# A change to a kernel

A Trainium2 kernel in raw Bass. Each change is traced through the code before it is run; then its result is given, and at the end why.

## The inputs

From the reference program:

~~~python
D_MODEL = 1024
BATCH = 1
SEQ = 1024
DEPTH = 2
GRID_W = 64
CTX_LEN = 256
MLA_HEADS = 8
MLA_NOPE = 64
MLA_ROPE = 32
MLA_V = 64
MLA_QK = MLA_NOPE + MLA_ROPE
MLA_WIDTH = MLA_HEADS * MLA_V
Q_RANK = 256
KV_RANK = 128
SC_WIDTH = 256
SC_K = 3
CF_WIDTH = 256
CF_K = 31
D_MIX = MLA_WIDTH + SC_WIDTH + CF_WIDTH
IN_SPLITS = (Q_RANK, KV_RANK, MLA_ROPE, MLA_WIDTH, SC_WIDTH, SC_WIDTH, SC_WIDTH, SC_WIDTH, 2 * CF_WIDTH, CF_WIDTH)
D_IN = Q_RANK + KV_RANK + MLA_ROPE + MLA_WIDTH + 4 * SC_WIDTH + 3 * CF_WIDTH
ROPE_THETA = 10000.0
Q_BLOCK = 128
EPS = 1e-6
LN_EPS = 1e-5
DEPTH_2 = 1
N_BRANCH = 3
BRANCH_WIDTH = 512
SSM_HEADS = 8
SSM_HEAD_DIM = 64
SSM_INNER = 512
SSM_GROUPS = 2
SSM_STATE = 128
SSM_CONV = 4
SSD_CHUNK = 128
SSM_XBC = SSM_INNER + 2 * SSM_GROUPS * SSM_STATE
SB_HEADS = 4
SB_HEAD_DIM = 128
SB_INNER = 512
SB_BLOCK = 128
GDN_HEADS = 4
GDN_HEAD_DIM = 128
GDN_INNER = 512
GDN_CONV = 4
GDN_CHUNK = 64
MOE_GROUPS = 4
EXPERTS_PER_GROUP = 8
N_EXPERTS = 32
def setup_inputs(seed=0):
    out = dict(first_inputs(seed))
    for name, value in second_inputs(seed + 1).items():
        if name != "x":
            out[name + "_2"] = value
    return out
def setup_inputs(seed=0):
    import zlib
    import numpy as np
    out = dict(_drawn_inputs(seed))
    spreads = {}
    factors = {'ctx': 4.997,
     'q_norm_w': 8.0,
     'kv_norm_w': 8.0,
     'q_head_norm_w': 8.0,
     'k_head_norm_w': 8.0,
     'cf_conv_b': 7.451,
     'cf_ln_w': 8.0,
     'cf_ln_b': 8.0,
     'cf_pw_b': 7.261,
     'b_ada_2': 3.131,
     'norm_mix_2': 8.0,
     'norm_ffn_2': 6.846,
     'ssm_conv_b_2': 33.77,
     'ssm_d_2': 64.0,
     'ssm_norm_2': 8.0,
     'sb_q_norm_2': 8.0,
     'sb_k_norm_2': 8.0,
     'gdn_a_log_2': 2.676,
     'gdn_norm_2': 8.0,
     'b_group_2': 25.211,
     'b_router_2': 8.0}
    for name, (base, spread) in spreads.items():
        noise = np.random.default_rng([zlib.crc32(name.encode()), seed]).standard_normal(out[name].shape)
        drawn = base * np.exp(spread * noise) if base else spread * noise
        out[name] = jnp.asarray(drawn.astype(out[name].dtype))
    for name, factor in factors.items():
        out[name] = (out[name] * factor).astype(out[name].dtype)
    return out
~~~

## The kernel

This version passes the check below. Parts that the changes do not touch are left out, as marked.

~~~python
import collections
from contextlib import ExitStack, contextmanager
import numpy as np
import concourse.bass as bass
from concourse import mybir
ALU = mybir.AluOpType
ACT = mybir.ActivationFunctionType
AX = mybir.AxisListType
F32 = mybir.dt.float32
F32R = mybir.dt.float32r
P = 128
D = 1024
# ... lines 13 to 130 left out
def all_ones(k):
    return k.ones[:, :].unsqueeze(1).broadcast_to([P, DK, P])
# ... lines 133 to 157 left out
def norm_steps(nc, k, s, norm, ring, tiles):
# ... lines 159 to 165 left out
        for i, (t0, w, _) in enumerate(blocks):
            sp.dma_start(k.kept[:, :, t0:t0 + w], k.x[:, :, t0:t0 + w]).then_inc(kept_in[i], 16)
    def sums(pe, i, j):
        n, (t0, w, _) = i * DK + j, blocks[i]
        if i >= 2 and j == 0:
            pe.wait_ge(s.logged, i - 1)
        if summed is not None:
            if j == 0:
                nc.tensor.matmul(ps[i % 2][:, 0:w], k.ones[:, :], summed[:, t0:t0 + w], start=True, stop=True)\
# ... lines 175 to 177 left out
        nc.tensor.matmul(ps[i % 2][:, 0:w], k.ones[:, :], sq[n % 4][:, 0:w], start=j == 0, stop=j == DK - 1)\
# ... lines 179 to 223 left out
    def vector(dve):
# ... lines 225 to 227 left out
        nc.vector.tensor_tensor(factor[:, :, :], factor[:, :, :],
                                col(k, norm.weight, 0, DK).unsqueeze(2).broadcast_to([P, DK, 2]), ALU.mult).then_inc(s.factored, 1)
# ... lines 230 to 467 left out
def conv_branches(nc, k, l, w_in, cf_pw, blocks, u, sc, ring, norm):
# ... lines 469 to 475 left out
    with ExitStack() as es:
# ... lines 477 to 518 left out
        with ExitStack() as es2, stage(nc, names) as s, nc.Block() as block:
# ... lines 520 to 542 left out
            def _(pe):
                for b in range(nb):
                    for c in range(2):
                        last = nc.tensor.matmul(mean[b][:, 0:w_ids[b]], k.ones[:, :], zb(c, b), start=c == 0, stop=c == 1)
                    last.then_inc(s.summed, 1)
                for b in range(nb):
                    pe.wait_ge(s.squared, 2 * (b + 1))
                    for c in range(2):
                        last = nc.tensor.matmul(var[b][:, 0:w_ids[b]], k.ones[:, :], sq(c, b),
# ... lines 552 to 606 left out
        t0, w, _ = blocks[b]
        return nc.scalar.activation(cq[:, c, t0:t0 + w], ps, ACT.Copy)
    def evac_kv(p, c, b, ps, slot):
        t0, w, _ = blocks[b]
# ... lines 611 to 615 left out
def attention(nc, k, a, l, last, cq, ckv, kr, ahead):
# ... lines 617 to 635 left out
    for kind, _, _ in made:
# ... lines 637 to 664 left out
    with ExitStack() as es, stage(nc, names) as s, nc.Block() as block:
# ... lines 666 to 679 left out
        S = [es.enter_context(psum(nc, f"scores{i}", [P, 512], F32)) for i in range(2)]
# ... lines 681 to 706 left out
        def _(pool):
# ... lines 708 to 713 left out
            one = k.ones[QK:QK + 1, 0:1].broadcast_to([1, T1])
# ... lines 715 to 721 left out
        def _(pe):
# ... lines 723 to 746 left out
            def sum_squares(g, i):
# ... lines 748 to 751 left out
                nc.tensor.matmul(J[0:QK, 3, 0:w], k.ones[0:QK, 0:QK], squares_of(i), start=True, stop=True)\
# ... lines 753 to 822 left out
            def sum_latent(i):
# ... lines 824 to 828 left out
                for c in range(len(chunks)):
                    m = nc.tensor.matmul(S[i % 2][:, 0:w], k.ones[:, :], lat_sq[i % 2][:, 512 * c:512 * c + w],
# ... lines 831 to 1097 left out
def project_residual(nc, k, name, w, src, src_r, blocks, mod, gate_at, kept, sums=None, ahead=None):
# ... lines 1099 to 1104 left out
    with ExitStack() as es, stage(nc, names) as s, nc.Block() as block:
# ... lines 1106 to 1154 left out
        def _(pe):
            if sums:
                for n in range(conds * n_chunks):
                    last = nc.tensor.matmul(sum_ps[:, n:n + 1], acc[:, n * P:(n + 1) * P], k.ones[:, 0:1],
# ... lines 1159 to 1245 left out
def opening(nc, k, a, ring, summed):
    sources = [(a.ctx[0], 0), (a.x[0], CTX)]
    tiles = [(ap[i * P:(i + 1) * P, :], t0 + i * P) for ap, t0 in sources for i in range(ap.shape[0] // P)]
    rows, _ = vector_rows(a)
# ... lines 1250 to 1258 left out
    with ExitStack() as es, stage(nc, names) as s, nc.Block() as block:
# ... lines 1260 to 1273 left out
        def _(pool):
            nc.gpsimd.memset(raw[:, :, :], 0.0).then_inc(s.cleared, 1)
            nc.gpsimd.memset(k.ones[:, :], 1.0).then_inc(s.cleared, 1)
# ... lines 1277 to 1447 left out
def over_heads(m, n):
    return m.unsqueeze(1).broadcast_to([P, n, P])
def over_tokens(c, n, w):
    return c.unsqueeze(2).broadcast_to([P, n, w])
def delta_inputs(nc, k, a, v, ring, summed):
# ... lines 1453 to 1460 left out
    with ExitStack() as es, stage(nc, names) as s, nc.Block() as block:
# ... lines 1462 to 1504 left out
        def _(pe):
# ... lines 1506 to 1509 left out
            def sum_squares(m):
# ... lines 1511 to 1513 left out
                for b in range(2):
                    last = nc.tensor.matmul(sums[m % 2][:, b, :], k.ones[:, :], sq[:, m % 2, 512 * b:512 * (b + 1)],
# ... lines 1516 to 1608 left out
        def _(dve):
# ... lines 1610 to 1642 left out
            step(nc.vector.tensor_tensor(x[:, :, :], turned[:, :, 0:DECAYS],
                                         bias[:, :].unsqueeze(1).broadcast_to([P, NT2, DECAYS]), ALU.add))
# ... lines 1645 to 1647 left out
            step(nc.vector.scalar_tensor_tensor(k.decay[:, :, :], x[:, :, :], -1.0,
                                                rate[:, :].unsqueeze(1).broadcast_to([P, NT2, DECAYS]),
                                                ALU.mult, ALU.mult))
def delta_prepare(nc, k, v, d):
# ... lines 1652 to 1655 left out
    with ExitStack() as es, stage(nc, names) as s, nc.Block() as block:
# ... lines 1657 to 1671 left out
        def _(sp):
            sp.wait_ge(s.cleared, 1)
            for image in (d.image0, d.image1):
                rows = image.rearrange("n (a b) -> (n a) b", b=512).rearrange("(g p) b -> p g b", p=P)
                sp.dma_start(rows, zero[:, :].unsqueeze(1).broadcast_to([P, rows.shape[1], 512])).then_inc(s.zeroed, 16)
# ... lines 1677 to 1688 left out
        def _(pe):
            def row(out, src, i, sem):
                nc.tensor.matmul(out[:, :, :].rearrange("p h t -> p (h t)"), k.ones[:, :],
# ... lines 1692 to 1800 left out
def invert_blocks(nc, d):
    def program(block, s, walk, prime):
        @block.vector
        def _(dve):
# ... lines 1805 to 1810 left out
            for t in range(1, SUB):
                terms = t2[:, 0:t * t].rearrange("p (s u) -> p s u", u=t)
                col_ = n[:, 0:t, t:t + 1].rearrange("p u o -> p o u").broadcast_to([P, t, t])
# ... lines 1814 to 2055 left out
def stick_breaking(nc, k, a):
# ... lines 2057 to 2087 left out
        here = slice(512 * (m % 2), 512 * (m % 2) + 512)
        return k.y[:, m // 2, here], k.y[:, 8 + m // 2, here]
    with ExitStack() as es, stage(nc, names) as s, nc.Block() as block:
# ... lines 2091 to 2100 left out
        bank = [es.enter_context(psum(nc, f"sbb{i}", [P, 512], F32)) for i in range(8)]
# ... lines 2102 to 2144 left out
        def _(pe):
# ... lines 2146 to 2166 left out
            def norm_sum(p):
# ... lines 2168 to 2174 left out
                nc.tensor.matmul(norm_out(p)[:, :], k.ones[:, :], sq[p % 2][:, :], start=True, stop=True).then_inc(s.summed, 1)
# ... lines 2176 to 2211 left out
            def delta_sum(m):
                pe.wait_ge(s.d_squared, m + 1)
                pe.wait_ge(s.logged, 5 + m)
                nc.tensor.matmul(norm_bank[:, :], k.ones[:, :], d_sq[:, :], start=True, stop=True).then_inc(s.d_summed, 1)
# ... lines 2216 to 2421 left out
def scan_and_merge(nc, k, a, xbc_rows, merged_rows):
# ... lines 2423 to 2436 left out
    with ExitStack() as es:
# ... lines 2438 to 2441 left out
        with ExitStack() as es2, stage(nc, names) as s, nc.Block() as block:
# ... lines 2443 to 2524 left out
            def _(pool):
                nc.gpsimd.memset(st[:, :, :], 0.0).then_inc(s.state_set, 1)
                for n in range(NS):
# ... lines 2528 to 2531 left out
                    nc.gpsimd.tensor_tensor(hi[:, u, :, :], w[:, u, :, :], over_heads(k.ones[:, :], DK + BK), ALU.mult)\
# ... lines 2533 to 2537 left out
            def _(pe):
                def state_free(c):
# ... lines 2540 to 2545 left out
                    for i in range(2):
                        nc.tensor.matmul(row_bank[i][:, :], k.ones[:, :], ua[:, 4 * i:4 * i + 4, :].rearrange("p h t -> p (h t)"),
# ... lines 2548 to 2588 left out
                def norm_sums(c):
                    pe.wait_ge(s.squared, c + 1)
                    for g in range(G):
                        for j in range(2):
                            m = nc.tensor.matmul(norm_ps[:, g, :], k.ones[:, :], sq[:, 2 * g + j, :], start=j == 0, stop=j == 1)
# ... lines 2594 to 2688 left out
            def _(dve):
# ... lines 2690 to 2701 left out
                def decay_parts(c):
# ... lines 2703 to 2731 left out
                    V.tensor_tensor(xdec[:, :, :], xdt[:, :, :], seg[:, :, P - 1:P].broadcast_to([P, H, HD]), ALU.mult)\
# ... lines 2733 to 2747 left out
                def next_state(c):
# ... lines 2749 to 2752 left out
                    V.tensor_tensor(st[:, :, :], st[:, :, :], ea[:, :, P - 1:P].broadcast_to([P, H, HD]), ALU.mult).then_inc(s.state_scaled, 1)
# ... lines 2754 to 2808 left out
def ffn_route(nc, k, a, r, mod, shift_at, scale_at):
    T, G, E, NB = NT2, N_GROUPS, PER_GROUP, N_BLOCKS
    CH = 2 * T
    names = ("loaded factored weighted spread0 spread1 kept0 kept1 turned squared rooted rowed shifted stored const_made "
             "raw_made raw_kept logits_made dve_step act_step rounded onehot_ready ranks_made places_ready table_made")
    with ExitStack() as es, stage(nc, names) as s, nc.Block() as block:
# ... lines 2815 to 2836 left out
        both = sb("both", [P, T, N_EXPERTS], F32R)
# ... lines 2838 to 2843 left out
        place = sb("places", [P, 2, CH])
        value = sb("slot_values", [P, 2, 2, T])
        cmp = sb("block_cmp", [P, SPARE, N_EXPERTS])
        bef = sb("block_f", [P, LOOPED + 1])
        here = es.enter_context(psum(nc, "route_ps", [P, 8, 512], F32))
        raw_ps = here[0:ROUTES, 0:2, :]
        x_ps = [here[:, 2 + 2 * u:4 + 2 * u, :].rearrange("p a b -> p (a b)") for u in range(2)]
        f_ps, s_ps = here[:, 6:8, :].rearrange("p a b -> p (a b)"), here[:, 0:2, :].rearrange("p a b -> p (a b)")
        lg_ps = here[:, 6, 0:T * ROUTES].rearrange("p (t n) -> p t n", t=T)
        const_ps = here[:, 7, 0:ROUTES]
        rank_ps = here[:, 2, 0:T * N_EXPERTS].rearrange("p (t n) -> p t n", t=T)
        cnt_ps = here[:, 3, 0:N_EXPERTS]
        table_ps = here[:, 4, 0:2 * NB].rearrange("p (c b) -> p c b", c=2)
        rows = k.h[:, :, :].rearrange("p a b -> p (a b)")[:, 0:T * D].rearrange("p (t d) -> p t d", d=D)
        shift = mod[:, shift_at:shift_at + DK, 0:1]
        def row(start, n, at, reps):
            v = iotas[:, start:start + n]
            return v.unsqueeze(1).broadcast_to([P, reps, n]) if at else v
        @block.sync
        def _(sp):
            loads = [(w[:, :, 0:G], a.w_group_2[0].rearrange("(k p) n -> p k n", p=P)),
                     (w[:, :, G:ROUTES], a.w_router_2[0].rearrange("(k p) n -> p k n", p=P)),
                     (bias[:, 0:G], a.b_group_2[0].partition_broadcast(P)),
                     (bias[:, G:ROUTES], a.b_router_2[0].partition_broadcast(P)),
                     (iotas[:, :], a.iotas)]
            for dst, src in loads:
                sp.dma_start(dst, src).then_inc(s.loaded, 16)
            for u in range(2):
                for dst, src, sem in ((r.wg[u], a.w_gate_2, r.gate_in[u]), (r.wu[u], a.w_up_2, r.up_in[u])):
                    sp.dma_start(dst[:, :, :], src[0, u].rearrange("(k p) n -> p k n", p=P)).then_inc(sem, 16)
            for t in range(T):
                sp.wait_ge(s.shifted, t + 1)
                sp.dma_start(r.rows[t * P:(t + 1) * P, :], rows[:, t, :]).then_inc(s.stored, 16)
            sp.wait_ge(s.stored, 16 * T)
            for u in range(2):
                sp.dma_start(r.wd[u], a.w_down_2[0, u].rearrange("(k p) n -> p k n", p=P)).then_inc(r.down_in[u], 16)
        @block.gpsimd
        def _(pool):
            nc.gpsimd.memset(r.idx[:, NB:NB + 1, :], 2 * SEQ).then_inc(r.pad_set, 1)
            for u in range(2):
                nc.gpsimd.memset(r.xb[u][:, :], 0.0).then_inc(r.pad_set, 1)
            for t in range(T):
                if t == 0:
                    pool.wait_ge(s.kept1, 1)
                pool.wait_ge(s.rowed, t + 1)
                nc.gpsimd.tensor_tensor(rows[:, t, :], rows[:, t, :], s_rows[:, :], ALU.add).then_inc(s.shifted, 1)
        @block.tensor
        def _(pe):
            def turn_tile(t):
                if t >= 2:
                    pe.wait_ge(s.rowed, t - 1)
                for j in range(DK):
                    m = nc.tensor.transpose(x_ps[t % 2][:, j * P:(j + 1) * P], k.x[:, j, CTX + t * P:CTX + (t + 1) * P],
                                            k.ident)
                m.then_inc(s.turned, 1)
            def raw_logits(j):
                for b in range(2):
                    m = nc.tensor.matmul(raw_ps[:, b, :], fw[:, j, :], k.x[:, j, CTX + 512 * b:CTX + 512 * (b + 1)],
                                         start=j == 0, stop=j == DK - 1)
                m.then_inc(s.raw_made, 1)
            turn_tile(0)
            turn_tile(1)
            for j in range(DK):
                m = nc.tensor.transpose(s_ps[:, j * P:(j + 1) * P], shift[:, j, :].broadcast_to([P, P]), k.ident)
            m.then_inc(s.spread1, 1)
            pe.wait_ge(s.factored, 1)
            for j in range(DK):
                m = nc.tensor.transpose(f_ps[:, j * P:(j + 1) * P], factor[:, j:j + 1].broadcast_to([P, P]), k.ident)
            m.then_inc(s.spread0, 1)
            pe.wait_ge(s.kept1, 1)
            pe.wait_ge(s.weighted, 1)
            for j in range(DK):
                raw_logits(j)
                if j + 2 < T:
                    turn_tile(j + 2)
            pe.wait_ge(s.kept0, 1)
            for j in range(DK):
                m = nc.tensor.matmul(const_ps, shift[:, j, :].broadcast_to([P, P]), w[:, j, :], start=j == 0, stop=j == DK - 1)
            m.then_inc(s.const_made, 1)
            pe.wait_ge(s.raw_kept, 1)
# ... lines 2924 to 2929 stand in the diff
            for d in range(1, T):
                nc.tensor.matmul(rank_ps[:, d:T, :], ones_r[:, :], both[:, 0:T - d, :], start=False, stop=d == T - 1)
# ... lines 2932 to 2942 stand in the diff
            nc.scalar.preload_act_table_set(LN_EXP)
            nc.scalar.activation(before_r[:, :], k.mats[:, BEFORE, :], ACT.Copy).then_inc(s.rounded, 1)
            nc.scalar.activation(ones_r[:, :], k.ones[:, :], ACT.Copy).then_inc(s.rounded, 1)
            act.wait_ge(s.spread1, 1)
            nc.scalar.activation(s_rows[:, :], s_ps, ACT.Copy).then_inc(s.kept1, 1)
            act.wait_ge(s.spread0, 1)
            nc.scalar.activation(f_rows[:, :], f_ps, ACT.Copy).then_inc(s.kept0, 1)
            for t in range(T):
                act.wait_ge(s.turned, t + 1)
                nc.scalar.activation(lane_f[:, 0:DK, :].rearrange("p a b -> p (a b)"), x_ps[t % 2], ACT.Square,
                                     accum_out=ss[:, t:t + 1]).then_inc(s.squared, 1)
                act.wait_ge(s.squared, t + 1)
                step(nc.scalar.activation(ss[:, t:t + 1], ss[:, t:t + 1], ACT.Ln, bias=k.eps, scale=1.0 / D))
                nc.scalar.activation(rt[:, t:t + 1], ss[:, t:t + 1], ACT.Exp, scale=-0.5).then_inc(s.rooted, 1)
            act.wait_ge(s.raw_made, DK)
            nc.scalar.activation(raw[:, :], raw_ps.rearrange("p a b -> p (a b)"), ACT.Copy).then_inc(s.raw_kept, 1)
            act.wait_ge(s.dve_step, DVE_EXP0)
            step(nc.scalar.activation(ge[:, :, :], ge[:, :, :], ACT.Exp))
            act.wait_ge(s.dve_step, DVE_EXP1)
            step(nc.scalar.activation(m2[:, :], m2[:, :], ACT.Exp))
        @block.vector
        def _(dve):
            step = Chain(dve, s.dve_step)
            V = nc.vector
            def spread(x, n):
                return x[:, :].unsqueeze(2).broadcast_to([P, T, n])
            def first_onehot(dst, x, top, start, n):
                iota = row(start, n, True, T)
                c = cand[:, :, 0:n]
                step(V.tensor_tensor(c, x, spread(top, n), ALU.is_equal))
                step(V.scalar_tensor_tensor(c, c, -64.0, iota, ALU.mult, ALU.add))
                step(V.tensor_reduce(first[:, :], c, AX.X, ALU.min))
                step(V.tensor_scalar(first[:, :], first[:, :], 64.0, None, ALU.add))
                step(V.tensor_tensor(dst, iota, spread(first, n), ALU.is_equal))
            step(V.tensor_scalar(factor[:, :], mod[:, scale_at:scale_at + DK, 0], 1.0, None, ALU.add))
            V.tensor_tensor(factor[:, :], factor[:, :], col(k, "norm_ffn", 0, DK), ALU.mult).then_inc(s.factored, 1)
            V.memset(one[:, :], 1.0)
            dve.wait_ge(s.factored, 1)
            dve.wait_ge(s.loaded, 80)
            V.tensor_tensor(fw[:, :, :], w[:, :, :], factor[:, :].unsqueeze(2).broadcast_to([P, DK, ROUTES]), ALU.mult)\
                .then_inc(s.weighted, 1)
            ids = iotas[:, IOTA_TOKEN:IOTA_TOKEN + T]
            for c in range(2):
                for i in range(2):
                    step(V.tensor_scalar(value[:, c, i, :], ids, float(c * i * SEQ - 2 * SEQ), None, ALU.add))
            dve.wait_ge(s.kept0, 1)
            for t in range(T):
                dve.wait_ge(s.rooted, t + 1)
                V.scalar_tensor_tensor(rows[:, t, :], x_ps[t % 2], rt[:, t:t + 1], f_rows[:, :], ALU.mult, ALU.mult)\
                    .then_inc(s.rowed, 1)
            dve.wait_ge(s.const_made, 1)
            step(V.tensor_tensor(bias[:, :], const_ps, bias[:, :], ALU.add))
            dve.wait_ge(s.logits_made, 1)
            step(V.tensor_tensor(lg[:, :, :], lg_ps, spread(rt, ROUTES), ALU.mult))
            step(V.tensor_tensor(lg[:, :, :], lg[:, :, :], bias[:, :].unsqueeze(1).broadcast_to([P, T, ROUTES]), ALU.add))
            step(V.tensor_reduce(gm[:, :], lg[:, :, 0:G], AX.X, ALU.max))
            step(V.tensor_tensor(ge[:, :, :], lg[:, :, 0:G], spread(gm, G), ALU.subtract))
            assert step.n == DVE_EXP0
            first_onehot(goh[:, :, :], lg[:, :, 0:G], gm, IOTA_GROUP, G)
            step(V.tensor_tensor(pick[:, :, :, :], lg[:, :, G:ROUTES].rearrange("p t (g e) -> p t g e", g=G),
                                 goh[:, :, :].unsqueeze(3).broadcast_to([P, T, G, E]), ALU.mult))
            step(V.tensor_reduce(val[:, :, :], pick[:, :, :, :].rearrange("p t g e -> p t e g"), AX.X, ALU.add))
            step(V.tensor_reduce(m1[:, :], val[:, :, :], AX.X, ALU.max))
            first_onehot(oh[0][:, :, :], val[:, :, :], m1, IOTA_EXPERT, E)
            step(V.scalar_tensor_tensor(val2[:, :, :], oh[0][:, :, :], -1e30, val[:, :, :], ALU.mult, ALU.add))
            step(V.tensor_reduce(gi[:, :], val2[:, :, :], AX.X, ALU.max))
            step(V.tensor_tensor(m2[:, :], gi[:, :], m1[:, :], ALU.subtract))
            assert step.n == DVE_EXP1
            first_onehot(oh[1][:, :, :], val2[:, :, :], gi, IOTA_EXPERT, E)
            for i in range(2):
                step(V.tensor_tensor(full[i][:, :, :, :], goh[:, :, :].unsqueeze(3).broadcast_to([P, T, G, E]),
                                     oh[i][:, :, :].unsqueeze(2).broadcast_to([P, T, G, E]), ALU.mult))
            fl = [f[:, :, :, :].rearrange("p t g e -> p t (g e)") for f in full]
            V.tensor_tensor(both[:, :, :], fl[0], fl[1], ALU.add).then_inc(s.onehot_ready, 1)
            dve.wait_ge(s.act_step, T + 2)
            step(V.tensor_reduce(gs[:, :], ge[:, :, :], AX.X, ALU.add))
            step(V.tensor_scalar(m1[:, :], m2[:, :], 1.0, None, ALU.add))
            step(V.tensor_tensor(m1[:, :], m1[:, :], gs[:, :], ALU.mult))
            step(V.reciprocal(r.weight[:, 0, :], m1[:, :]))
            step(V.tensor_tensor(r.weight[:, 1, :], r.weight[:, 0, :], m2[:, :], ALU.mult))
            dve.wait_ge(s.ranks_made, 1)
            experts_iota = iotas[:, IOTA_BLOCK:IOTA_BLOCK + N_EXPERTS]
            step(V.tensor_tensor(more[:, :, :], cnt_ps.unsqueeze(2).broadcast_to([P, N_EXPERTS, 7]),
# ... lines 3026 to 3031 left out
            step(V.scalar_tensor_tensor(pos[:, :, :], rank_ps, float(P) - 0.5,
                                        nb[:, :].unsqueeze(1).broadcast_to([P, T, N_EXPERTS]), ALU.is_ge, ALU.mult))
            step(V.scalar_tensor_tensor(pos[:, :, :], experts_iota.unsqueeze(1).broadcast_to([P, T, N_EXPERTS]), float(P),
# ... lines 3035 to 3044 left out
            for i in range(2):
                at = slice(i * T, (i + 1) * T)
                step(V.tensor_tensor(lane[:, at, :], row(IOTA_LANE, P, True, T),
                                     place[:, 0, at].unsqueeze(2).broadcast_to([P, T, P]), ALU.is_equal))
                step(V.tensor_tensor(spot, row(IOTA_BLOCK, NB, True, T),
                                     place[:, 1, at].unsqueeze(2).broadcast_to([P, T, NB]), ALU.is_equal))
                for c in range(2):
                    m = V.tensor_tensor(blocks_r[:, at, c, :], spot,
                                        value[:, c, i, :].unsqueeze(2).broadcast_to([P, T, NB]), ALU.mult)
# ... lines 3054 to 3058 left out
            step(V.tensor_tensor(cmp[:, :, :], bend[:, :].unsqueeze(1).broadcast_to([P, SPARE, N_EXPERTS]),
                                 iotas[:, IOTA_BLOCK:IOTA_BLOCK + SPARE].unsqueeze(2).broadcast_to([P, SPARE, N_EXPERTS]),
# ... lines 3061 to 3068 left out
            step(V.tensor_tensor(ev, iotas[:, IOTA_BLOCK:IOTA_BLOCK + SPARE:2],
                                 bend[:, N_EXPERTS - 1:N_EXPERTS].broadcast_to([P, SPARE // 2]), ALU.is_lt))
# ... lines 3071 to 3073 left out
def experts(nc, k, a, r):
    w_gate, w_up, w_down = a.w_gate_2[0], a.w_up_2[0], a.w_down_2[0]
    FIXED, PIECES, RING = N_EXPERTS - 2, 8, 4
    def count(b, per, extra):
# ... lines 3078 to 3081 left out
    with ExitStack() as es:
# ... lines 3083 to 3088 left out
        with stage(nc, names) as s, nc.Block() as block:
# ... lines 3090 to 3106 left out
            def _(sp):
                def load(dst, src, e, sem):
                    sp.dma_start(dst, src[bass.ds(e, 1)].rearrange("o (k p) n -> p (o k) n", p=P)).then_inc(sem, 16)
                def load_up(b, u, e):
                    sp.wait_ge(s.used, count(b, 8, 4 - 2 * PIECES))
                    load(r.wg[u][:, :, :], w_gate, e, r.gate_in[u])
                    sp.wait_ge(s.used, count(b, 8, 8 - 2 * PIECES))
# ... lines 3114 to 3122 left out
                with sp.Fori(0, turns) as i:
# ... lines 3124 to 3127 left out
                    for u in range(2):
                        sp.wait_ge(s.d_made, count((i, FIXED + u), 2, -2))
                        load(wd[u], w_down, e[u], down_in[u])
            @block.gpsimd
            def _(pool):
# ... lines 3133 to 3155 left out
                with pool.Fori(0, turns) as i:
                    for c in range(2):
                        b = (i, FIXED + 1 + c)
                        u = 1 - c
                        pool.wait_ge(s.xt_made, count(b, 2, -2))
                        listed(ix[u], 2 * i + (FIXED + 1 + c), 0)
                        gather(u, ix[u][:, :])
                        pool.wait_ge(s.d_kept, count(b, 2, -6))
                        listed(sx[u], 2 * i + (FIXED - 3 + c), 1)
                        scatter(u, sx[u][:, :])
                for c in range(3):
                    u = (1 + c) % 2
                    pool.wait_ge(s.d_kept, count((turns, FIXED - 3 + c), 2, 2))
# ... lines 3169 to 3174 left out
            def _(pe):
                def turn_x(b, u):
                    pe.wait_ge(gathered[u], count(b, 8, 16 - 8 * u))
                    for half in range(2):
                        if later(b):
                            pe.wait_ge(s.x_rest, count(b, 2, half - 1))
# ... lines 3181 to 3184 left out
                def gate_up(b, u):
                    pe.wait_ge(s.x_rest, count(b, 2, 2))
                    for p in range(PIECES):
                        if p == 0 and later(b):
                            pe.wait_ge(s.silu_done, count(b, 1, 0))
                        if p == 4 and later(b):
                            pe.wait_ge(s.mult_done, count(b, 1, 0))
                        pe.wait_ge(s.w_rest, count(b, PIECES, p + 1))
# ... lines 3193 to 3198 left out
                def turn_a(b, u):
                    pe.wait_ge(s.mult_done, count(b, 1, 1))
                    if later(b):
                        pe.wait_ge(s.a_kept, count(b, 1, 0))
# ... lines 3203 to 3205 left out
                def down(b, u):
                    pe.wait_ge(s.a_kept, count(b, 1, 1))
                    pe.wait_ge(down_in[u], count(b, 8, 16 - 8 * u))
                    for half in range(2):
                        if later(b):
                            pe.wait_ge(s.d_kept, count(b, 2, half - 1))
# ... lines 3212 to 3233 left out
            def _(act):
                def round_weights(b, u, p):
                    if p == 0:
                        act.wait_ge(r.gate_in[u], count(b, 8, 16 - 8 * u))
                    if p == 4:
                        act.wait_ge(r.up_in[u], count(b, 8, 16 - 8 * u))
                    if p >= RING or later(b):
                        act.wait_ge(s.used, count(b, PIECES, p - RING + 1))
                    nc.scalar.activation(w_hi[:, p % RING, :, :], weights(u, p, False), ACT.Copy).then_inc(s.w_hi, 1)
                def round_x(b):
                    for half in range(2):
                        act.wait_ge(s.xt_made, count(b, 2, half + 1))
                        nc.scalar.activation(x_hi[:, 4 * half:4 * half + 4, :], xp[half][:, :, :], ACT.Copy)\
                            .then_inc(s.x_hi, 1)
                def gate(b):
                    act.wait_ge(s.used, count(b, PIECES, 4))
                    if later(b):
                        act.wait_ge(s.mult_done, count(b, 1, 0))
                    nc.scalar.activation(sg[:, :], gp[:, :], ACT.Silu).then_inc(s.silu_done, 1)
                def keep_a(b):
                    act.wait_ge(s.a_made, count(b, 1, 1))
                    if later(b):
                        act.wait_ge(s.d_made, count(b, 2, 0))
# ... lines 3257 to 3282 left out
            def _(dve):
                def take_rest(b, u, p):
                    dve.wait_ge(s.w_hi, count(b, PIECES, p + 1))
                    nc.vector.tensor_tensor(weights(u, p, True), weights(u, p, False), w_hi[:, p % RING, :, :].bitcast(F32),
                                            ALU.subtract).then_inc(s.w_rest, 1)
                def rest_x(b):
                    for half in range(2):
                        dve.wait_ge(s.x_hi, count(b, 2, half + 1))
# ... lines 3291 to 3293 left out
                def multiply(b, u):
                    dve.wait_ge(s.silu_done, count(b, 1, 1))
                    dve.wait_ge(s.used, count(b, PIECES, 8))
                    if later(b, 1):
                        dve.wait_ge(s.a_made, count(b, 1, -1))
                    nc.vector.tensor_tensor(ab[u][:, :], up[:, :], sg[:, :], ALU.mult).then_inc(s.mult_done, 1)
                def keep_rows(b, u):
                    if later(b, 1):
                        dve.wait_ge(stored[u], count(b, 8, -8 * u))
                    for half in range(2):
                        dve.wait_ge(s.d_made, count(b, 2, half + 1))
# ... lines 3305 to 3329 left out
def combine(nc, k, r, mod, gate_at, out):
    HELD = 4
    names = "spread_ready spread_made spread_kept in0 in1 in2 in3 weighed turned dve_step out_ready out0 out1"
    with ExitStack() as es, stage(nc, names) as s, nc.Block() as block:
# ... lines 3334 to 3350 left out
        def _(pe):
            pe.wait_ge(s.spread_ready, 1)
            for h in range(2):
                nc.tensor.matmul(gps[h][:, :], k.ones[:, :], ig[:, 4 * h:4 * h + 4, :].rearrange("p c t -> p (c t)"),
# ... lines 3355 to 3371 left out
        def _(dve):
            nc.vector.tensor_tensor(ig[:, :, :], over_heads(k.ident, DK),
                                    mod[:, gate_at:gate_at + DK, 0:1].broadcast_to([P, DK, P]), ALU.mult)\
# ... lines 3375 to 3461 left out
        here = slice(NOPE + i * half, NOPE + (i + 1) * half)
# ... lines 3463 to 3470 left out
def program(nc, a, out):
    k = named()
    with ExitStack() as es:
        def sb(n, shape):
            return es.enter_context(sbuf(nc, n, shape, F32))
        k.ones = sb("ones", [P, P])
# ... lines 3477 to 3509 left out
~~~

## The check

Each version is built for the chip and then run in the instruction-level simulator with its race detector on. The run must end, and the outputs must be finite and agree with the reference within bounds. A version can fail by a data race, a semaphore race, a deadlock, NaN or inf, wrong values, a read of memory that it has not written, or a refusal by the build. The simulator fills memory that was never written with NaN and refuses most reads of bytes that still belong to an earlier tile.

## Change 1, to the kernel above

~~~diff
--- before.py
+++ after.py
@@ -2924,6 +2924,11 @@
             for t in range(T):
                 m = nc.tensor.transpose(lg_ps[:, t, :], raw[:, t * P:(t + 1) * P], k.ident[0:ROUTES, 0:ROUTES])
             m.then_inc(s.logits_made, 1)
+            def fill(count):
+                for _ in range(count):
+                    nc.tensor.matmul(here[:, 2, :], k.ones[:, :], k.ones[:, 0:1].broadcast_to([P, 512]), start=True, stop=True)
+            pe.wait_ge(s.rowed, T)
+            fill(9)
             pe.wait_ge(s.rounded, 2)
             pe.wait_ge(s.onehot_ready, 1)
             nc.tensor.matmul(rank_ps[:, :, :], before_r[:, :], both[:, :, :], start=True, stop=False)
@@ -2932,11 +2937,13 @@
             for t in range(T):
                 m = nc.tensor.matmul(cnt_ps, ones_r[:, :], both[:, t, :], start=t == 0, stop=t == T - 1)
             m.then_inc(s.ranks_made, 1)
+            fill(9)
             for n in range(CH):
                 if n % T == 0:
                     pe.wait_ge(s.places_ready, 2 if n else 1)
                 m = nc.tensor.matmul(table_ps[:, :, :], lane[:, n, :], blocks_r[:, n, :, :], start=n == 0, stop=n == CH - 1)
             m.then_inc(s.table_made, 1)
+            fill(6)
         @block.scalar
         def _(act):
             step = Chain(act, s.act_step)
~~~

### Trace

1. The diff, in order.
   - Hunk 1, after the `logits_made` transposes: defines `fill(count)`, which issues `count` matmuls to `here[:, 2, :]` (PSUM bank 2, all 512 fp32 columns). The stationary operand is `k.ones[:, :]`, the moving operand `k.ones[:, 0:1].broadcast_to([P, 512])`, with `start=True, stop=True` and no semaphore increment. It then adds `pe.wait_ge(s.rowed, T)` and `fill(9)`.
   - Hunk 2: `fill(9)` after the `cnt_ps` matmul that increments `ranks_made`.
   - Hunk 3: `fill(6)` after the matmul that increments `table_made`.

2. Operands. `k.ones` is `sb("ones", [P, P])` in F32, set by `nc.gpsimd.memset(k.ones[:, :], 1.0)` in `opening`, long before this stage. Other matmuls already use it as stationary operand and, as `k.ones[:, 0:1]`, as moving operand. The new view has a step of 0 along the free axis, and its partitions still come from dim 0. The output is 512 fp32, exactly one 2 KiB bank, which the Trainium skill's PSUM page gives as the limit for one matmul. No refusal is visible here.

3. Who else uses bank 2? `x_ps[0]` is `here[:, 2:4, :]`, so banks 2 and 3; `x_ps[1]` is banks 4 and 5. `rank_ps` is `here[:, 2, 0:T * N_EXPERTS]`: with T = 1024/128 = 8 and 32 experts, columns 0 to 255 of bank 2. `cnt_ps` is bank 3, `table_ps` bank 4, `lg_ps` bank 6, `const_ps` bank 7.

4. First `fill(9)`: can ScalarE or VectorE still be reading `x_ps[0]`? For each t, ScalarE squares `x_ps[t % 2]` and increments `squared`, waits for it, and later increments `rooted`. VectorE waits `s.rooted, t + 1`, reads `x_ps[t % 2]` and increments `rowed`. At t = 0 `rowed` becomes 1, at t = 4 it becomes 5, at t = 7 it becomes 8. The new wait is for 8, so every reader of both halves has finished.

5. Can that wait hang? VectorE's eight `rowed` increments need `kept0`, `rooted` and the turned tiles. All eight `turn_tile` calls and the `f_ps` transposes stand earlier on TensorE. VectorE's wait on `const_made` comes after the loop and is also supplied earlier. The count of 8 is reached.

6. Does the first fill spoil the ranks? The next writer of bank 2 is `matmul(rank_ps[:, :, :], before_r..., start=True, stop=False)`, which covers all 256 rank columns and overwrites. The later `start=False` matmuls for d = 1 to 7 add onto that. Columns 256 to 511 keep fill values that no printed line reads. This place closes.

7. Second `fill(9)`: what does bank 2 hold now? The finished ranks. TensorE issues eight count matmuls into bank 3, the last with `m.then_inc(s.ranks_made, 1)`, then immediately nine matmuls over bank 2 columns 0 to 511. The first wait after that is `pe.wait_ge(s.places_ready, 2 if n else 1)`, which stands behind the fills.

8. Who reads the ranks, and when? VectorE passes `dve.wait_ge(s.ranks_made, 1)`, does steps on `cnt_ps` (some of them left out), and then runs `V.scalar_tensor_tensor(pos[:, :, :], rank_ps, float(P) - 0.5, ...)`. That read starts only after `ranks_made` is 1, the very event after which the fills are free to run. Does anything make TensorE wait for the read? No TensorE wait on a VectorE semaphore lies between the `ranks_made` increment and the fills; `places_ready` is waited on too late.

9. Consequence. The fill writes and the `rank_ps` read touch the same bytes of bank 2 on all 128 partitions, in either order. The skill's PSUM page says a TensorE write and a VectorE read in one bank and quadrant at once raise a collision that the chip does not arbitrate. If the fills win, each rank becomes the product of ones over 128 partitions, 128.0, so token places would be wrong as well. The missing ordering does not depend on the schedule.

10. Third `fill(6)`: TensorE reaches it after `places_ready` 2, whose increments come from VectorE's place and table steps. These need `pos`, hence follow the rank read on that engine. `table_ps` in bank 4 is untouched. No new conflict shows there.

11. Weighing. The second fill against the `pos` read is unordered on every schedule, and a race detector would report it before any output is compared. Wrong ranks would be the follow-on symptom. The forecast is a data race on PSUM bank 2.

Verdict before the run: it fails with a data race (chance of passing: 3 in 100).

### Result

The version failed with a data race.

~~~text
PsumBankConflict: PSUM bank conflict (core 0): DVE READ(route_ps_26005) and the earlier PE WRITE(route_ps_26005) both use PSUM bank 2, partitions 0-31, and nothing orders them: the earlier instruction is PE instruction #11578 and engine DVE is only synchronized with PE instructions through #11569.
Prior Instruction I-26219 :  PE Matmult out=[dt.float32@route_ps_26005_set+1024:[[4096, 128], [1, 512]]] in=[dt.float32@ones_49_set:[[128, 128], [0, 512]], dt.float32@ones_49_set:[[128, 128], [1, 128]]] start_tensor_calc=True stop_tensor_calc=True tile_size=(128, 128) tile_position=(0, 0) 
Current Instruction I-26426 : DVE TensorScalarPtr wait:S[dve_step]>=44 out=[dt.float32@pos_25997_set:[[256, 128], [1, 256]]] in=[dt.float32@route_ps_26005_set+1024:[[4096, 128], [1, 256]], 127.5, dt.float32@n_blocks_25994_set:[[32, 128], [0, 8], [1, 32]]] op0=AluOpType.is_ge reverse0=False op1=AluOpType.mult reverse1=False apply_transpose=False is_tensor_scalar_addr=False is_scalar_tensor_tensor=True is_tensor_tensor_scan=False negate_second_output=False  update:S[dve_step]++1
~~~

## Trying a fix

Steps 7 and 8 found this: PE #11578 is the ninth fill after #11569, the `ranks_made` matmul; the DVE instruction is the `pos` read of bank 2. A repair must separate them; bank 0, idle after `raw_kept`, does so without delaying the fills.

~~~diff
--- before.py
+++ after.py
@@ -2927,5 +2927,5 @@
             def fill(count):
                 for _ in range(count):
-                    nc.tensor.matmul(here[:, 2, :], k.ones[:, :], k.ones[:, 0:1].broadcast_to([P, 512]), start=True, stop=True)
+                    nc.tensor.matmul(here[:, 0, :], k.ones[:, :], k.ones[:, 0:1].broadcast_to([P, 512]), start=True, stop=True)
             pe.wait_ge(s.rowed, T)
             fill(9)
~~~

Bank 0 holds only `s_ps` and `raw_ps`. ScalarE's reads of them end with `kept1` and `raw_kept`, both awaited on TensorE before any fill. All three fills then avoid ranks, counts and table, and no count changes. The remaining risk is a left-out line that reads bank 0 late, or a conflict of the last six fills with the next stage; both look unlikely. Chance of passing: 93 in 100.

The patched version passed the check.

The run confirms that the fills in bank 0 clear the conflict and that no second fault shows in the simulator; the patched version was not run on a chip. The patch cures the fault and gives up nothing of the change: all three fills stay. The second one is still unordered against the rank read, but it now writes another bank. The forecast's view of left-out lines and the next stage was a guess that this run did not contradict.

## Why change 1 failed

The rule, from the message and the skill's PSUM page, is that accesses of two engines to one bank and quadrant must be ordered. Before the change, no TensorE write of this stage went into bank 2 after `ranks_made`. A chip could compute wrong ranks (not run): the skill page says colliding reads mostly return wrong data, and fills that finish first leave 128.0 in place of every rank.

The trace in hindsight. The forecast was right, and steps 7 and 8 decided it. The message's read pattern [1, 256] at route_ps+1024 confirms the 256 rank columns of step 3. Step 10 rested partly on left-out lines, since the printed code does not show where `places_ready` is incremented. The result shows which order this run took where step 9 allowed either: the fill came first. The pass of the patched version, with the same input operands and `pe.wait_ge(s.rowed, T)` kept, agrees with steps 2 and 5 in the simulator. The trace named no second fault.

To carry over. When matmuls are added between existing ones, check for each insertion point which accesses of other engines to the target PSUM bank and quadrants may still be to come or under way, and whether a wait, direct or through a chain, orders the added matmuls against them. An increment carried by an earlier matmul releases the reader but does not hold back the matmuls that follow.
